# A change to a kernel

A Trainium2 kernel in Tile for eight cores. Each change is traced through the code before it is run; then its result is given, and at the end why.

## The inputs

From the reference program:

~~~python
D_MODEL = 1024
BATCH = 1
SEQ = 512
DEPTH = 1
N_HEADS = 8
HEAD_DIM = 64
ATTN_WIDTH = N_HEADS * HEAD_DIM
MOBA_BLOCK = 256
MOBA_TOPK = 3
Q_CHUNK = 128
POOL_WINDOWS = (2, 4, 8, 16)
N_POOL_GROUPS = len(POOL_WINDOWS)
POOL_WIDTH = D_MODEL // 2
POOL_GROUP_IN = POOL_WIDTH // N_POOL_GROUPS
POOL_GROUP_OUT = D_MODEL // N_POOL_GROUPS
N_BRANCHES = 2
IN_PROJ_WIDTH = 3 * ATTN_WIDTH + POOL_WIDTH + N_BRANCHES * D_MODEL
N_EXPERT_GROUPS = 4
EXPERTS_PER_GROUP = 8
N_EXPERTS = N_EXPERT_GROUPS * EXPERTS_PER_GROUP
TOP_K_INNER = 2
EXPERT_HIDDEN = 256
N_ADA = 6
EPS = 1e-6
kernel_name = "hybrid_moba_pool_hiermoe_adaln"
_drawn_inputs = setup_float32
def setup_float32(seed: int = 0) -> dict:
    key = jax.random.key(0)
    ks = jax.random.split(key, 24)
    f32 = jnp.float32
    L, D = DEPTH, D_MODEL
    def nrm(k, shape, s):
        return jax.random.normal(k, shape, f32) * s
    return {
        "x": nrm(ks[0], (BATCH, SEQ, D), 1.0),
        "c": nrm(ks[1], (BATCH, D), 1.0),
        "w_ada": nrm(ks[2], (L, D, N_ADA * D), 0.5 * D ** -0.5),
        "b_ada": nrm(ks[3], (L, N_ADA * D), 0.01),
        "norm1": 1.0 + nrm(ks[4], (L, D), 0.05),
        "w_in": nrm(ks[5], (L, D, IN_PROJ_WIDTH), D ** -0.5),
        "q_norm": 1.0 + nrm(ks[6], (L, HEAD_DIM), 0.05),
        "k_norm": 1.0 + nrm(ks[7], (L, HEAD_DIM), 0.05),
        "w_attn_up": nrm(ks[8], (L, ATTN_WIDTH, D), ATTN_WIDTH ** -0.5),
        "w_pool": nrm(ks[9], (L, N_POOL_GROUPS, POOL_GROUP_IN, POOL_GROUP_OUT), POOL_GROUP_IN ** -0.5),
        "pool_scale": 1.0 + nrm(ks[10], (L, D), 0.1),
        "w_out": nrm(ks[11], (L, D, D), D ** -0.5),
        "norm2": 1.0 + nrm(ks[12], (L, D), 0.05),
        "w_router_g": nrm(ks[13], (L, D, N_EXPERT_GROUPS), D ** -0.5),
        "b_router_g": nrm(ks[14], (L, N_EXPERT_GROUPS), 0.01),
        "w_router_e": nrm(ks[15], (L, D, N_EXPERTS), D ** -0.5),
        "b_router_e": nrm(ks[16], (L, N_EXPERTS), 0.01),
        "w1": nrm(ks[17], (L, N_EXPERT_GROUPS, EXPERTS_PER_GROUP, D, EXPERT_HIDDEN), D ** -0.5),
        "w3": nrm(ks[18], (L, N_EXPERT_GROUPS, EXPERTS_PER_GROUP, D, EXPERT_HIDDEN), D ** -0.5),
        "w2": nrm(ks[19], (L, N_EXPERT_GROUPS, EXPERTS_PER_GROUP, EXPERT_HIDDEN, D), EXPERT_HIDDEN ** -0.5),
    }
def setup_float32(seed=0):
    import zlib
    import numpy as np
    out = dict(_drawn_inputs(seed))
    spreads = {}
    factors = {'b_ada': 4.5,
     'norm1': 5.324,
     'q_norm': 8.0,
     'k_norm': 8.0,
     'pool_scale': 3.319,
     'norm2': 3.939,
     'b_router_g': 8.0,
     'b_router_e': 8.0}
    for name, (base, spread) in spreads.items():
        noise = np.random.default_rng([zlib.crc32(name.encode()), seed]).standard_normal(out[name].shape)
        drawn = base * np.exp(spread * noise) if base else spread * noise
        out[name] = __import__('jax').numpy.asarray(drawn.astype(out[name].dtype))
    for name, factor in factors.items():
        out[name] = (out[name] * factor).astype(out[name].dtype)
    return out
def setup_inputs():
    return {k: jnp.asarray(v).astype(jnp.bfloat16) for k, v in setup_float32(0).items()}
~~~

## The kernel

This version passes the check below. Parts that the changes do not touch are left out, as marked.

~~~python
import numpy as np
import ml_dtypes
from concourse import mybir
import concourse.bass as bass
F = mybir.dt.float32
BF = mybir.dt.bfloat16
FR = mybir.dt.float32r
H = mybir.dt.float16
ET = mybir.EngineType
U32 = mybir.dt.uint32
ALU = mybir.AluOpType
ACT = mybir.ActivationFunctionType
AX = mybir.AxisListType
ALL = [list(range(8))]
EIGHT = ("core_a", "core_b", "hbm")
EPS = 1e-6
NEG = -1e30
SLOTS = 64
def input_shard_spec():
    grp = ("core_a", "core_b")
    return {
        "w_ada": (None, EIGHT, None),
        "c": (None, EIGHT),
        "w_pool": (None, grp, None, "hbm"),
        "w1": (None, grp, "hbm", None, None),
        "w3": (None, grp, "hbm", None, None),
        "w2": (None, grp, "hbm", None, None),
    }
def _consts():
# ... lines 30 to 55 left out
    return cb.astype(ml_dtypes.bfloat16), cf, tab
def kernel(tc, ins, outs):
    nc = tc.nc
    cbn, cfn, tabn = _consts()
    cb_d = nc.inline_tensor(cbn, name="kc_cb")
    cf_d = nc.inline_tensor(cfn, name="kc_cf")
    tab_d = nc.inline_tensor(tabn, name="kc_tab")
    with tc.sbuf_pool(name="sb", bufs=1) as sb, tc.psum_pool(name="ps", bufs=8) as pp, \
            tc.sbuf_pool(name="mx", bufs=1) as mxp:
        _body(tc, ins, outs, sb, pp, mxp, cb_d, cf_d, tab_d)
def _body(tc, ins, outs, sb, pp, mxp, cb_d, cf_d, tab_d):
    nc = tc.nc
    V, S, G, T, SY = nc.vector, nc.scalar, nc.gpsimd, nc.tensor, nc.sync
    out = outs[0]
    HAND = {ET.PE, ET.Activation, ET.DVE, ET.SP, ET.Pool}
    def st(shape, dt, name, **kw):
        return sb.tile(shape, dt, name=name, **kw)
    def after(a, b):
        tc.add_manual_dep(a.ins, b.ins.name,
                          mybir.DependencyInfo(mybir.DependencyClass.Sync, mybir.DependencyReason.DATA), reason="pace")
    def bank(shape=(128, 512), dt=F, name="bank"):
        return pp.tile(list(shape), dt, name=name, tag="b")
    def bcast(dst, src, pattern, n=None):
        kw = {"repeat": pattern} if " S p" not in pattern.split("->")[0] and "S" not in pattern.split("->")[0] else {"rearrange": pattern}
        with tc.collective(replica_groups=ALL, shared_outs=[dst], sems=1) as cc:
            (recv,) = cc.sems
            inc = cc.remote_dma_broadcast_einops(dst, src, remote_sem=recv, **kw)
            cc.wait_inc(recv, inc, acquire=[dst])
    def warm(n, src, first=None):
        d = bank(name="warm")
        for i in range(n):
            m = T.matmul(d[:], src[:, 0:128], src[:, 0:512], start=True, stop=True)
            if first is not None and i == 0:
                after(m, first)
    ROW = [128, 8, 64]
    kept = {}
    with tc.manual_schedule(engines=HAND):
        pools = _early(**locals())
    _dense(nc, tc, V, S, G, T, SY, st, mxp, bank, bcast, **kept)
    for p in pools:
        p.__exit__(None, None, None)
def _early(tc, ins, outs, sb, pp, mxp, cb_d, cf_d, tab_d, nc, V, S, G, T, SY, out, HAND, st, after, bank, bcast, ROW, warm, kept):
    ea = tc.sbuf_pool(name="ea", bufs=1)
    eap = ea.__enter__()
    e1 = tc.sbuf_pool(name="e1", bufs=1)
    e1p = e1.__enter__()
    def et(shape, dt, name, **kw):
        return eap.tile(shape, dt, name=name, **kw)
    S.preload_act_table_set("natural_log_exp_and_others")
    vecs = et([128, 128], BF, "vecs")
    V.memset(vecs[:], 0.0)
    ccol = st([128, 1], BF, "ccol")
    SY.dma_start(out=ccol[:], in_=ins["c"][0, :].rearrange("(p o) -> p o", o=1))
    wada = e1p.tile([128, 2048], BF, name="wada", offset=0)
    SY.dma_start(out=wada[:, 0:1024], in_=ins["w_ada"][0, :, 0:1024])
    SY.dma_start(out=wada[:, 1024:2048], in_=ins["w_ada"][0, :, 1024:2048])
    cb = st([128, 896], BF, "cb")
    SY.dma_start(out=cb[:, 0:128], in_=cb_d[:, 0:128])
    xt = e1p.tile([128, 4, 1024], BF, name="xt", offset=4096)
    for i in range(4):
        SY.dma_start(out=xt[:, i, :], in_=ins["x"][0, i * 128:(i + 1) * 128, :])
    eva = st([128, 8, 16], F, "eva")
    evb = st([128, 8, 32], F, "evb")
    ada_cc = tc.collective(replica_groups=ALL, shared_outs=[eva[:]], sems=1)
    cc = ada_cc.__enter__()
    G.dma_start(out=vecs[0:48, :], in_=ins["b_ada"][0, :].rearrange("(a b) -> a b", b=128))
    G.dma_start(out=vecs[48:56, :], in_=ins["norm1"][0, :].rearrange("(a b) -> a b", b=128))
    G.dma_start(out=vecs[56:64, :], in_=ins["norm2"][0, :].rearrange("(a b) -> a b", b=128))
    G.dma_start(out=vecs[64:65, 0:64], in_=ins["q_norm"][:, :])
    G.dma_start(out=vecs[64:65, 64:128], in_=ins["k_norm"][:, :])
    G.dma_start(out=cb[:, 128:896], in_=cb_d[:, 128:896])
    ident = cb[:, 0:128]
    maskS = cb[:, 128:256]
    sel24 = cb[0:24, 256:268]
    sel32 = cb[0:32, 288:304]
    onesb = cb[:, 640:768]
    pid = SY.partition_id()
    p2 = pid >> 1
    epsc = st([128, 1], F, "epsc")
    V.memset(epsc[:], EPS)
    onesf = et([128, 128], F, "onesf")
    V.memset(onesf[:], 1.0)
    hb = e1p.tile([128, 128], F, name="hb", offset=24576)
    V.memset(hb[:], 0.0)
    V.memset(hb[0:64, 0:64], 1.0 / 64)
    V.memset(hb[64:128, 64:128], 1.0 / 64)
    onesH = et([128, 128], FR, "onesH")
    ones1 = st([128, 2], FR, "ones1")
    V.tensor_copy(onesH[:], hb[:])
    V.tensor_copy(ones1[:], onesf[:, 0:2])
    p32 = et([128, 528], F, "p32")
    sbt = et([128, 528], F, "sbt")
    V.memset(p32[:, 0:16], 0.0)
    th = st([128, 1], F, "th")
    S.activation(th[:], ccol[:], ACT.Exp, scale=-1.0)
    V.tensor_scalar(th[:], th[:], 1.0, None, op0=ALU.add)
    V.reciprocal(th[:], th[:])
    ca = st([128, 1], F, "ca")
    V.tensor_tensor(ca[:], th[:], ccol[:], op=ALU.mult)
    chl = st([128, 2], BF, "chl")
    V.tensor_copy(chl[:, 0:1], ca[:])
    V.tensor_tensor(chl[:, 1:2], ca[:], chl[:, 0:1], op=ALU.subtract)
    mod = st([128, 48], F, "mod")
    def ada_mm(wada, c0, c1, nm):
        n = c1 - c0
        ps = bank((128, n, 2), F, "adaps")
        for j in range(n):
            T.matmul(ps[:, j, :], wada[:, j * 128:(j + 1) * 128], chl[:], start=True, stop=True)
        return ps
    def ada_sum(ps, nm):
        part = st([128, ps.shape[1]], F, "part" + nm)
        return part, V.tensor_reduce(part[:], ps[:], axis=AX.X, op=ALU.add)
    def ada_recv(every, c0, c1):
        red = V.tensor_reduce(mod[:, c0:c1], every[:].rearrange("p r f -> p f r"), axis=AX.X, op=ALU.add)
        V.tensor_tensor(mod[:, c0:c1], mod[:, c0:c1], badaT[:, c0:c1], op=ALU.add)
        return red
    adaa = ada_mm(wada, 0, 16, "a")
    parta, reda = ada_sum(adaa, "a")
    inc = cc.remote_dma_broadcast_einops(eva[:], parta[:], remote_sem=cc.sems[0], repeat="R p f -> S p R f")
    cc.wait_inc(cc.sems[0], inc, acquire=[eva[:]])
    ada_cc.__exit__(None, None, None)
    win = et([128, 8, 320], BF, "win")
    wi = ins["w_in"]
    def load_win(off, idx, n, o):
        return SY.dma_start(out=win[:, :, o:o + n], in_=wi[0, :, bass.ds(idx * n + off, n)].rearrange("(k p) n -> p k n", p=128))
    after(load_win(0, pid, 64, 0), reda)
    load_win(512, pid, 64, 64)
    load_win(1024, pid, 64, 128)
    load_win(1536, p2, 128, 192)
    tab = st([128, 24], F, "tab")
    SY.dma_start(out=tab[:], in_=tab_d[bass.ds(pid, 1), :].broadcast_to([128, 24]))
    wpl = st([128, 128], BF, "wpl")
    SY.dma_start(out=wpl[:], in_=ins["w_pool"][0, 0, :, :])
    psb = st([128, 1], BF, "psb")
    SY.dma_start(out=psb[:], in_=ins["pool_scale"][0, bass.ds(pid * 128, 128)].rearrange("(p o) -> p o", o=1))
    xo = e1p.tile([64, 1024], BF, name="xo", offset=24576)
    SY.dma_start(out=xo[:], in_=ins["x"][0, bass.ds(pid * 64, 64), :])
    wadb = e1p.tile([128, 4096], BF, name="wadb", offset=16384)
    for i in range(4):
        SY.dma_start(out=wadb[:, i * 1024:1024 + i * 1024], in_=ins["w_ada"][0, :, 2048 + i * 1024:3072 + i * 1024])
    wg = et([128, 8, 256], FR, "wg")
    gpid = G.partition_id()
    def load_gate(q):
        return G.dma_start(out=wg[:, :, q * 128:(q + 1) * 128],
                           in_=wi[0, :, bass.ds(gpid * 128 + 2048 + 1024 * q, 128)].rearrange("(k p) n -> p k n", p=128))
    wup = mxp.tile([128, 8, 1024], BF, name="wup", offset=0)
    upv = ins["w_attn_up"][0, :, :].rearrange("(h d) n -> d h n", d=64)
    for i in range(8):
        SY.dma_start(out=wup[0:64, i, :], in_=upv[:, i, :])
    wr = st([128, 8, 40], BF, "wr")
    br = st([1, 40], BF, "br")
    V.memset(wr[:], 0.0)
    V.memset(br[:], -3e38)
    SY.dma_start(out=wr[:, :, 0:4], in_=ins["w_router_g"][0, :, :].rearrange("(k p) n -> p k n", p=128))
    SY.dma_start(out=wr[:, :, 8:40], in_=ins["w_router_e"][0, :, :].rearrange("(k p) n -> p k n", p=128))
    SY.dma_start(out=br[:, 0:4], in_=ins["b_router_g"][:, :])
    SY.dma_start(out=br[:, 8:40], in_=ins["b_router_e"][:, :])
    wout = mxp.tile([128, 8, 1024], BF, name="wout", offset=16384)
    wov = ins["w_out"][0, :, :].rearrange("(k p) n -> p k n", p=128)
    for i in range(8):
        for h in range(2):
            SY.dma_start(out=wout[:, i, 512 * h:512 * h + 512], in_=wov[:, i, 512 * h:512 * h + 512])
    cf = st([128, 322], F, "cf")
    SY.dma_start(out=cf[:], in_=cf_d[:, :])
    xps = [bank((128, 2, 512), BF, "xp") for _ in range(4)]
    warm(2, wada)
    for i in range(4):
        for k in range(8):
            T.transpose(xps[k // 2][:, k % 2, i * 128:(i + 1) * 128], xt[:, i, k * 128:(k + 1) * 128], ident)
        if i == 2:
            vps = bank((128, 128), BF, "vps")
            T.transpose(vps[:], vecs[:], ident)
    warm(4, xt[:, 0, :])
    ssq = st([128, 4], F, "ssq")
    junk = e1p.tile([128, 1024], BF, name="junk", offset=12288)
    junk2 = e1p.tile([128, 1024], BF, name="junk2", offset=14336)
    S.activation(junk[:], xt[:, 0, :], ACT.Square, accum_out=ssq[:, 0:1])
    S.activation(junk[:], xt[:, 1, :], ACT.Square, accum_out=ssq[:, 1:2])
    V.scalar_tensor_tensor(junk2[:], xt[:, 2, :], 1.0, xt[:, 2, :], op0=ALU.mult, op1=ALU.mult, accum_out=ssq[:, 2:3])
    S.activation(junk[:], xt[:, 3, :], ACT.Square, accum_out=ssq[:, 3:4])
    vt = st([128, 96], F, "vt")
    V.tensor_copy(vt[:], vps[:, 0:96])
    badaT, n1T, n2T = vt[:, 0:48], vt[:, 48:56], vt[:, 56:64]
    gain = st([128, 1], F, "gain")
    V.tensor_scalar(gain[0:64, :], vt[0:64, 64:65], 0.125, None, op0=ALU.mult)
    V.tensor_copy(gain[64:128, :], vt[64:128, 64:65])
    ada_recv(eva, 0, 16)
    A1 = st([128, 8], F, "A1")
    V.scalar_tensor_tensor(A1[:], mod[:, 8:16], 1.0, n1T, op0=ALU.add, op1=ALU.mult)
    hh = et([128, 8, 512], BF, "hh")
    hl = et([128, 8, 512], BF, "hl")
    B1 = st([128, 8, 2], BF, "B1")
    B1g = st([128, 8, 2], FR, "B1g")
    hr = {}
    def widen(eng, k):
        hr[k] = e1p.tile([128, 512], FR, name="hr%d" % k, offset=2048 * ORD.index(k))
        eng.tensor_tensor(hr[k][:], hh[:, k, :], hl[:, k, :], op=ALU.add)
    rc = st([128, 12], F, "rc")
    rc2 = st([128, 2, 12], BF, "rc2")
    lnr = st([128, 4], F, "lnr")
    qk = bank(name="qk")
    pz = bank(name="pz")
    zbp = None
    rcT = et([24, 128], BF, "rcT")
    rsb = et([128, 512], F, "rsb")
    rib = et([128, 512], F, "rib")
    zb = st([128, 4], F, "zb")
    def zcol(ps, o, k, parts):
        for h in parts:
            T.matmul(ps[:], win[:, k, o:o + 128], h[:, k, :], start=(k == 0 and h is hh), stop=(k == 7 and h is hl),
                     skip_group_check=True)
    def zshift(g, o, n):
        for k in range(8):
            T.matmul(zbp[0:n, g, :], win[:, k, o:o + n], B1[:, k, :], start=(k == 0), stop=(k == 7))
        V.tensor_reduce(zb[0:n, g:g + 1], zbp[0:n, g, :], axis=AX.X, op=ALU.add)
    def rows(dst, r0):
        for i in range(4):
            T.matmul(dst[:, i * 128:(i + 1) * 128], sel24[:, r0 + i:r0 + i + 1].to_broadcast([24, 128]), rcT[:], start=True, stop=True)
    vz = bank((128, 4, 64), F, "vz")
    ORD = (0, 2, 4, 6, 1, 3, 5, 7)
    def vcol(k):
        for h in (hh, hl):
            for i in range(4):
                T.matmul(vz[:, i, :], h[:, k, i * 128:(i + 1) * 128], win[:, k, 128:192], start=(k == 0 and i == 0 and h is hh),
                         stop=(k == 7 and h is hl), skip_group_check=True)
    def hi(ps, o, k):
        T.matmul(ps[:], win[:, k, o:o + 128], hh[:, k, :], start=(k == 0), stop=False, skip_group_check=True)
    def lo(ps, o, k):
        T.matmul(ps[:], win[:, k, o:o + 128], hl[:, k, :], start=False, stop=(k == 7), skip_group_check=True)
    for ki, k in enumerate(ORD):
        xk = xps[k // 2][:, k % 2, :]
        S.activation(hh[:, k, :], xk, ACT.Copy, scale=A1[:, k:k + 1])
        if ki in (2, 5):
            xf = e1p.tile([128, 512], F, name="xf%d" % ki, offset={2: 12288, 5: 14336}[ki])
            S.activation(xf[:], xk, ACT.Copy, scale=A1[:, k:k + 1])
            G.tensor_tensor(hl[:, k, :], xf[:], hh[:, k, :], op=ALU.subtract)
            if ki == 2:
                widen(G, ORD[0])
            else:
                load_gate(0)
                load_gate(1)
                widen(G, ORD[1])
                widen(G, ORD[2])
                widen(G, ORD[3])
                widen(G, ORD[4])
        else:
            V.scalar_tensor_tensor(hl[:, k, :], xk, A1[:, k:k + 1], hh[:, k, :], op0=ALU.mult, op1=ALU.subtract)
        hi(qk, 0, k)
        if ki > 0:
            lo(qk, 0, ORD[ki - 1])
        if 2 < ki < 7:
            vcol(ORD[ki - 3])
        if 4 < ki < 7:
            hi(pz, 192, ORD[ki - 5])
        if ki == 6:
            S.copy(rcT[:], rps[:])
        if ki == 3:
            S.activation(lnr[:], ssq[:], ACT.Ln, scale=1.0 / 1024, bias=epsc[:, 0:1])
            S.activation(rc[:, 0:4], lnr[:], ACT.Exp, scale=-0.5)
            S.activation(rc[:, 4:8], lnr[:], ACT.Exp, scale=0.5)
            V.tensor_copy(B1[:, :, 0:1], mod[:, 0:8].unsqueeze(2))
            V.tensor_tensor(B1[:, :, 1:2], mod[:, 0:8].unsqueeze(2), B1[:, :, 0:1], op=ALU.subtract)
            V.tensor_copy(B1g[:, :, 0:1], mod[:, 0:8].unsqueeze(2))
            V.tensor_tensor(B1g[:, :, 1:2], mod[:, 0:8].unsqueeze(2), B1g[:, :, 0:1], op=ALU.subtract)
            V.tensor_scalar(rc[:, 8:12], ssq[:], EPS / 1024, EPS * EPS, op0=ALU.mult, op1=ALU.add)
            V.tensor_copy(rc2[:, 0, :], rc[:])
            V.tensor_tensor(rc2[:, 1, :], rc[:], rc2[:, 0, :], op=ALU.subtract)
        if ki == 5:
            rps = bank((24, 128), BF, "rps")
            T.transpose(rps[:], rc2[:].rearrange("p a b -> p (a b)"), ident)
    zbp = bank((128, 4, 2), F, "zbp")
    for k in range(8):
        T.matmul(zbp[:, 0, :], win[:, k, 0:128], B1[:, k, :], start=(k == 0), stop=(k == 7))
    V.tensor_reduce(zb[:, 0:1], zbp[:, 0, :], axis=AX.X, op=ALU.add)
    rbp = bank(name="rbp")
    rows(rbp, 4)
    S.copy(rib[:], rbp[:])
    vcol(ORD[4])
    vcol(ORD[5])
    lo(qk, 0, 7)
    qf = et([128, 512], F, "qf")
    qsq = et([128, 512], FR, "qsq")
    rq = et([128, 512], F, "rq")
    qkn = et([128, 512], F, "qkn")
# ... lines 340 to 343 left out
    C = [slice(0, 256), slice(256, 512)]
    msq = [bank((128, 256), F, "msq") for _ in range(2)]
    for a in range(2):
        V.scalar_tensor_tensor(qf[:, C[a]], rib[:, C[a]], zb[:, 0:1], qk[:, C[a]], op0=ALU.mult, op1=ALU.add)
        S.activation(qsq[:, C[a]], qf[:, C[a]], ACT.Square)
    widen(V, ORD[6])
    widen(V, ORD[7])
    def msqmm(a):
        for i in range(2):
            T.matmul(msq[a][:, i * 128:(i + 1) * 128], sel24[:, 8 + 2 * a + i:9 + 2 * a + i].to_broadcast([24, 128]), rcT[:],
                     start=(i == 0), stop=False, skip_group_check=True)
        T.matmul(msq[a][:], onesH[:], qsq[:, C[a]], start=False, stop=True, skip_group_check=True)
    def qnorm(a):
        c = C[a]
        S.activation(rq[:, c], msq[a][:], ACT.Ln)
        S.activation(rq[:, c], rq[:, c], ACT.Exp, scale=-0.5)
        V.scalar_tensor_tensor(qkn[:, c], qf[:, c], gain[:, 0:1], rq[:, c], op0=ALU.mult, op1=ALU.mult)
    def qhi(a):
        c = C[a]
        S.copy(K1[64:128, c], qkn[64:128, c])
        S.copy(Lq[0:64, c], qkn[0:64, c])
        return G.tensor_copy(K1[0:64, c], qkn[64:128, c])
    def qlo(a):
        c = C[a]
        V.tensor_tensor(K2[64:128, c], qkn[64:128, c], K1[64:128, c], op=ALU.subtract)
        V.tensor_tensor(Lq[64:128, c], qkn[0:64, c], Lq[0:64, c], op=ALU.subtract)
        V.tensor_copy(K2[0:64, c], K2[64:128, c])
    rbp2 = bank(name="rbp2")
    vcol(ORD[6])
    vcol(ORD[7])
    rows(rbp2, 0)
    S.copy(rsb[:], rbp2[:])
    msqmm(0)
    msqmm(1)
    for k in ORD[2:]:
        hi(pz, 192, k)
    for k in range(8):
        lo(pz, 192, k)
    lag = nc.values_load(tab[0:1, 0:1].bitcast(mybir.dt.int32), engines=(ET.DVE,), min_val=0, max_val=14)
    qnorm(0)
    qnorm(1)
    qhi(0)
    qlo(0)
    kc = qhi(1)
    widen(G, ORD[5])
    for i in range(4):
        S.activation(vx[:, i, :], vz[:, i, :], ACT.Copy, scale=rc[:, i:i + 1])
    S.preload_act_table_set("exp_and_others")
    for i in range(8):
        after(G.tensor_copy(wup[64:128, i, :], wup[0:64, i, :]), kc)
    qlo(1)
    V.tensor_tensor(p32[:, 16:528], pz[:], rsb[:], op=ALU.mult)
    mneg = st([128, 4], F, "mneg")
    den = st([128, 4], F, "den")
    rden = st([128, 4], F, "rden")
    diag = et([128, 4, 128], F, "diag")
    P = et([128, 1280], F, "P")
    POFF = [0, 128, 384, 768]
    pT = [et([128, 384], FR, "pT0"), et([128, 512], FR, "pT1"), et([128, 384], FR, "pT2")]
    PT = {(0, 0): (0, 0), (0, 1): (0, 128), (1, 1): (0, 256), (0, 2): (1, 0), (0, 3): (1, 128), (1, 2): (1, 256), (1, 3): (1, 384),
          (2, 2): (2, 0), (2, 3): (2, 128), (3, 3): (2, 256)}
    at = et([128, 512], BF, "at")
    sps = {}
    def score(i):
        n = 128 * (i + 1)
        ps = sps[i] = bank((128, n), F, "sp")
        T.matmul(ps[:], Lq[:, i * 128:n], K1[:, 0:n], start=True, stop=False)
        T.matmul(ps[:], Lq[:, i * 128:n], K2[:, 0:n], start=False, stop=False)
        T.matmul(ps[:, i * 128:n], ident, maskS, start=False, stop=True)
    def softmax(i):
        n = 128 * (i + 1)
        V.reduce_max(mneg[:, i:i + 1], sps[i][:], axis=AX.X, negate=True)
        S.activation(P[:, POFF[i]:POFF[i] + n], sps[i][:], ACT.Exp, bias=mneg[:, i:i + 1], accum_out=den[:, i:i + 1])
    def recip(i):
        V.reciprocal(rden[:, i:i + 1], den[:, i:i + 1])
        V.tensor_scalar(diag[:, i, :], ident, rden[:, i:i + 1], None, op0=ALU.mult)
    tps = {}
    def turn(i):
        for j in range(i + 1):
            g, c0 = PT[(j, i)]
            if g not in tps:
                tps[g] = bank((128, (384, 512, 384)[g]), F, "tp")
            T.matmul(tps[g][:, c0:c0 + 128], P[:, POFF[i] + 128 * j:POFF[i] + 128 * j + 128], diag[:, i, :], start=True, stop=True)
    avs = {}
    def weigh(a):
        av = avs[a] = bank((64, 256), F, "av")
        n = 2 * a + 2
        for j in range(n):
            lo = max(128 * j, 256 * a)
            g, c0 = PT[(j, lo // 128)]
            w = 256 * a + 256 - lo
            T.matmul(av[:, 256 - w:256], vx[:, j, :], pT[g][:, c0:c0 + w], start=(j == 0), stop=(j == n - 1))
    def attend(a):
        S.activation(at[0:64, C[a]], avs[a][:], ACT.Identity, bias=zb[0:64, 1:2])
        return V.scalar_tensor_tensor(at[64:128, C[a]], avs[a][:], zb[0:64, 1:2], at[0:64, C[a]], op0=ALU.add, op1=ALU.subtract)
    pl = et([128, 512], F, "pl")
    plh = et([128, 512], BF, "plh")
    pll = et([128, 512], BF, "pll")
    def pool_sum():
        V.tensor_tensor_scan(sbt[:, 16:528], p32[:, 16:528], p32[:, bass.ds(lag, 512)], 0.0, op0=ALU.add, op1=ALU.subtract)
    def pool_end():
        V.scalar_tensor_tensor(pl[:, 16:512], sbt[:, 32:528], tab[:, 4:5], p32[:, 32:528], op0=ALU.mult, op1=ALU.subtract)
        V.tensor_tensor(pl[:, 0:16], sbt[:, 16:32], tab[:, 8:24], op=ALU.mult)
        V.tensor_tensor(pl[:, 0:16], pl[:, 0:16], p32[:, 16:32], op=ALU.subtract)
# ... lines 448 to 451 left out
    def gate_lin(q, ps):
        V.tensor_tensor(gpre[:, q, :], ps[:], rsb[:], op=ALU.mult)
    def gate_tanh(q, dst):
        S.activation(dst, gpre[:, q, :], ACT.Tanh, scale=0.5, bias=zbh[:, q:q + 1])
    gaz = bank(name="gaz")
    def gate(q, ps):
        for i, k in enumerate(ORD):
            T.matmul(ps[:], wg[:, k, q * 128:(q + 1) * 128], hr[k][:], start=(i == 0), stop=(i == 7))
# ... lines 460 to 474 left out
    gshs = e1p.tile([2, 256], F, name="gshs", offset=16384)
# ... lines 476 to 498 left out
    V.tensor_tensor(pll[:], pl[:], plh[:], op=ALU.subtract)
    V.tensor_reduce(zb[0:64, 1:2], zbp[0:64, 1, :], axis=AX.X, op=ALU.add)
    V.tensor_scalar(zbh[:], zbp[:, 2:4, 0], 0.5, None, op0=ALU.mult)
    gate_tanh(0, gsend[:, 0, :])
    inc = cc.remote_dma_broadcast_einops(grecv[0][:], gsend[:, 0, :], remote_sem=cc.sems[0], rearrange="R p (S t) -> S p R t")
    gate_lin(1, gpz)
    ada_recv(evb, 16, 48)
    g1 = st([128, 8], F, "g1")
    V.tensor_scalar(g1[:], mod[:, 16:24], 0.5, None, op0=ALU.mult)
    A2 = st([128, 8], F, "A2")
    V.scalar_tensor_tensor(A2[:], mod[:, 32:40], 1.0, n2T, op0=ALU.add, op1=ALU.mult)
    B2s = st([128, 8, 2], BF, "B2s")
    V.tensor_copy(B2s[:, :, 0:1], mod[:, 24:32].unsqueeze(2))
    V.tensor_tensor(B2s[:, :, 1:2], mod[:, 24:32].unsqueeze(2), B2s[:, :, 0:1], op=ALU.subtract)
    m2 = st([128, 2, 2, 8], BF, "m2")
    V.tensor_copy(m2[:, :, 0, :], B2s[:].rearrange("p k q -> p q k"))
    V.tensor_copy(m2[:, 0, 1, :], mod[:, 40:48])
    V.tensor_tensor(m2[:, 1, 1, :], mod[:, 40:48], m2[:, 0, 1, :], op=ALU.subtract)
    weigh(0)
    S.copy(pT[1][:], tps[1][:])
# ... lines 519 to 526 left out
    m2p = bank((32, 128), BF, "m2p")
    T.transpose(m2p[:], m2[:].rearrange("p a b c -> p (a b c)"), ident)
    m2T = st([32, 128], BF, "m2T")
    attend(0)
# ... lines 531 to 533 left out
    S.activation(bpe[:], bp[:], ACT.Copy, scale=psc[:, 0:1])
    V.scalar_tensor_tensor(gsend[:, 1, :], gpre[:, 1, :], 1.0, bpe[:], op0=ALU.add, op1=ALU.mult)
    inca = cc.remote_dma_broadcast_einops(arecv[:], at[:], remote_sem=cc.sems[1], rearrange="R p (S t) -> S p R t")
    incg = cc.remote_dma_broadcast_einops(grecv[1][:], gsend[:, 1, :], remote_sem=cc.sems[2], rearrange="R p (S t) -> S p R t")
# ... lines 538 to 543 left out
    for k in range(8):
        T.transpose(xops[:, k, :], xo[:, k * 128:(k + 1) * 128], ident[0:64, 0:64])
    xoT = st(ROW, F, "xoT")
    S.copy(xoT[:], xops[:])
    brp = bank((128, 40), F, "brp")
    for k in range(8):
        for q in range(2):
            T.matmul(brp[:], B2s[:, k, q:q + 1].to_broadcast([128, 128]), wr[:, k, :], start=(k == 0 and q == 0), stop=False)
    T.matmul(brp[:], onesb[0:1, :], br[:], start=False, stop=True)
    brow = st([128, 40], F, "brow")
    V.tensor_copy(brow[:], brp[:])
    g2r = st([128, 2, 512], F, "g2r")
    warm(2, wout[:, 0, :])
    for hf in range(2):
        gps = bank(name="gps")
# ... lines 559 to 562 left out
    e1.__exit__(None, None, None)
    la = tc.sbuf_pool(name="la", bufs=1, reuse_waits="tile")
    lap = la.__enter__()
    def lt(shape, dt, name, **kw):
        return lap.tile(shape, dt, name=name, **kw)
    w13 = [(lt if e > 1 else st)([128, 2, 8, 256], BF, "w13_%d" % e) for e in range(4)]
    w2 = [(lt if e > 1 else st)([128, 2, 1024], BF, "w2_%d" % e) for e in range(4)]
    def load_expert(e, qs=(0, 1), first=None):
        for q in qs:
            nm = ("w1", "w3")[q]
            for h in range(4):
                ld = SY.dma_start(out=w13[e][:, q, 2 * h:2 * h + 2], in_=ins[nm][0, 0, e, 256 * h:256 * h + 256, :].rearrange("(k p) n -> p k n", p=128))
                if first is not None and h == 0:
                    after(ld, first)
    def load_w2(e, first=None):
        for h in range(4):
            ld = SY.dma_start(out=w2[e][:, h // 2, 512 * (h % 2):512 * (h % 2) + 512], in_=ins["w2"][0, 0, e, 128 * (h // 2):128 * (h // 2) + 128, 512 * (h % 2):512 * (h % 2) + 512])
            if first is not None and h == 0:
                after(ld, first)
    load_expert(0)
    load_w2(0)
# ... lines 584 to 591 left out
def _late(mxp, nc, tc, V, S, G, T, SY, out, st, lt, after, bank, bcast, ROW, ident, onesb, ones1, cb, cf, wup, wout, wr, epsc,
          arecv, grecv, xoT, g1, A2, brow, g2r, B2s, mod, w13, w2, warm, load_expert, load_w2, **_):
    tri2 = cb[:, 384:512]
    islot = cb[:, 512:576]
# ... lines 596 to 613 left out
    PAIR = [slice(2 * m, 2 * m + 2) for m in range(4)]
# ... lines 615 to 617 left out
    def mlo(m):
        c = PAIR[m]
        G.tensor_tensor(ml[:, c], mg[:, c], mh[:, c], op=ALU.subtract)
    def gate2(eng, e, fc):
        w = w2[e][:, fc, :]
        eng.tensor_tensor(w, w, g2r[:].rearrange("p a b -> p (a b)"), op=ALU.mult)
    def gated(m):
        c = PAIR[m]
        V.scalar_tensor_tensor(mg[:, c], grecv[0][:, c], 1.0, bap[m][:], op0=ALU.add, op1=ALU.mult)
    def summed(m):
        c = PAIR[m]
        V.tensor_tensor(mg[:, c], mg[:, c], grecv[1][:, c], op=ALU.add)
        S.copy(mh[:, c], mg[:, c])
    gated(0)
# ... lines 632 to 646 left out
    def proj(n, k):
        for w in (mh, ml):
            T.matmul(mo[n % 4][:, n // 4, :], wout[:, k, n * 128:(n + 1) * 128], w[:, k, :],
                     start=(n < 4 and k == 0 and w is mh), stop=(k == 7 and w is ml), skip_group_check=True)
    for m in range(2):
        for n in range(8):
            for k in (2 * m, 2 * m + 1):
                proj(n, k)
    hc = [mxp.tile([128, 2, 256], BF, name="hc%d" % q, offset=1024 * q) for q in range(4)]
    hs = [mxp.tile([128, 2, 256], BF, name="hs%d" % q, offset=4096 + 1024 * q) for q in range(4)]
# ... lines 657 to 664 left out
    def turned(m):
        for dh in range(2):
            T.transpose(htp[m // 2][dh * 64:dh * 64 + 64, m % 2 * 128:m % 2 * 128 + 128], h2h[:, 4 * dh + m, :], ident)
    def token_rows(c):
        S.activation(ht[c][:], htp[c][:], ACT.Copy, scale=rs2[:, 0:1])
    def logits(m):
        for k in (m, m + 4):
            T.matmul(ms2[:], sq2[:, k].rearrange("p a b -> p (a b)"), onesb[:, 0:2], start=(k == 0), stop=(k == 7))
        for k in (m, m + 4):
            for hf in (0, 64):
                for w in (h2h, h2l):
                    T.matmul(lp[hf:hf + 64, :], w[:, k, :], wr[:, k, :], start=(k == 0 and w is h2h), stop=(k == 7 and w is h2l),
                             skip_group_check=True)
    for m in range(4):
# ... lines 679 to 682 left out
        for n in (m, m + 4):
            V.scalar_tensor_tensor(x2[:, n, :], mo[m][:, n // 4, :], g1[:, n:n + 1], xoT[:, n, :], op0=ALU.mult, op1=ALU.add)
        V.tensor_tensor(xa[:, c], x2[:, c], A2[:, c].unsqueeze(2).to_broadcast([128, 2, 64]), op=ALU.mult)
        S.copy(h2h[:, c], xa[:, c])
# ... lines 687 to 689 left out
        else:
            S.activation(sq2[:, c], xb, ACT.Square)
        if m == 3:
            turned(0)
# ... lines 694 to 701 left out
    tpid = T.partition_id()
    warm(4, xwarm)
    rs2 = st([128, 1], F, "rs2")
    S.activation(rs2[:], ms2[:, 0:1], ACT.Ln, scale=1.0 / 1024, bias=epsc[:, 0:1])
# ... lines 706 to 712 left out
    V.tensor_copy(iotau[:], iota4)
    V.scalar_tensor_tensor(lg[:], lp[:], rs2[:, 0:1], brow[:], op0=ALU.mult, op1=ALU.add)
    gl = lg[:, 0:8]
    g8 = st([128, 8], F, "g8")
    V.max(out=g8[:], in_=gl)
    gi = st([128, 8], U32, "gi")
    V.max_index(out=gi[:], in_max=g8[:], in_values=gl)
# ... lines 720 to 723 left out
    V.scalar_tensor_tensor(el[:], pen[:].unsqueeze(2).to_broadcast([128, 4, 8]), NEG,
                           lg[:, 8:40].rearrange("p (a b) -> p a b", a=4), op0=ALU.mult, op1=ALU.add)
    V.tensor_scalar(gneg[:], g8[:, 0:1], -1.0, None, op0=ALU.mult)
    gex = st([128, 4], F, "gex")
    gsum = st([128, 1], F, "gsum")
    S.activation(gex[:], lg[:, 0:4], ACT.Exp, bias=gneg[:, 0:1], accum_out=gsum[:])
    e8 = st([128, 8], F, "e8")
    elf = el[:].rearrange("p a b -> p (a b)")
    V.max(out=e8[:], in_=elf)
    best = st([128, 8], F, "best")
    V.tensor_reduce(best[:], el[:].rearrange("p a (c e) -> p (a c) e", e=4), axis=AX.X, op=ALU.max)
    pick = st([128, 32], BF, "pick")
    tco = st([128, 8], BF, "tco")
# ... lines 737 to 739 left out
    T.matmul(rko[:], tri2[0:64, :], tco[0:64], start=True, stop=True)
    warm(1, xwarm)
    ex = st([128, 1], F, "ex")
    S.activation(ex[:], e8[:, 0:1], ACT.Exp, scale=-1.0, bias=e8[:, 1:2])
# ... lines 744 to 746 left out
    V.max_index(out=ei[:], in_max=e8[:], in_values=elf)
# ... lines 748 to 755 left out
    cm2 = st([128, 32], F, "cm2")
    V.scalar_tensor_tensor(w12[:, 0:1], ex[:], 1.0, gsum[:], op0=ALU.add, op1=ALU.mult)
    V.reciprocal(w12[:, 0:1], w12[:, 0:1])
    V.tensor_scalar(cm2[:], iota32, eif[:, 1:2], None, op0=ALU.is_equal)
    hp = [bank((128, 2, 256), F, "hp") for _ in range(4)]
    def otm(a, rows):
        return ot[rows, a].rearrange("p r q -> p (r q)")
    def pack(c):
        for a in range(2):
            for dh in range(2):
                rows = slice(dh * 64, dh * 64 + 64)
                T.matmul(hp[2 * c + dh][:, a, :], otm(a, rows), ht[c][rows, :], start=(a == 0), stop=True, skip_group_check=True)
    def of_rows(src, dst):
        wp = bank((128, 2, 32), F, "wcp")
        for a in range(2):
            T.matmul(wp[:, a, :], otm(a, slice(0, 64)), src[0:64, :], start=(a == 0), stop=True, skip_group_check=True)
        return lambda: V.tensor_copy(dst[:], wp[:])
    ic = st([128, 2, 32], BF, "ic")
# ... lines 774 to 776 left out
    pack(1)
    warm(4, xwarm)
    fold()
    def row_send(q):
        (V.tensor_copy if q == 2 else S.copy)(hs[q][:], hp[q][:])
        return cc.remote_dma_broadcast_einops(hc[q][:].rearrange("p a f -> p (a f)"), hs[q][:].rearrange("p a f -> p (a f)"),
                                              remote_sem=cc.sems[q], rearrange="R (S p) f -> S (R p) f")
    def small(dst, src, sem):
        return cc.remote_dma_broadcast_einops(dst[:].rearrange("p a f -> p (a f)"), src[:].rearrange("p a f -> p (a f)"),
                                              remote_sem=cc.sems[sem], rearrange="R (S p) f -> S (R p) f")
    inci = small(ind, ic, 5)
# ... lines 788 to 795 left out
    T.matmul(posp[:, 1, :], onesb[:], ind[:, 0, mine], start=False, stop=True)
    warm(2, xwarm)
    oh = mxp.tile([128, 2, 4, 64], BF, name="oh", offset=28672)
    xg = mxp.tile([128, 8, 256], BF, name="xg", offset=24576)
# ... lines 800 to 803 left out
    V.tensor_tensor(w12[:, 1:2], w12[:, 0:1], ex[:], op=ALU.mult)
    V.scalar_tensor_tensor(cmh[:], cm2[:], w12[:, 1:2], cm[:], op0=ALU.mult, op1=ALU.add)
    b2 = mod[:, 24:32]
    KS = [4 * (q % 2) + 2 * (q // 2) + i for q in range(4) for i in range(2)]
    for n, k in enumerate(KS):
# ... lines 809 to 812 left out
        if n % 2:
            V.tensor_scalar(xg[:, k, :], gb[:], b2[:, k:k + 1], None, op0=ALU.add)
        else:
            S.activation(xg[:, k, :], gb[:], ACT.Identity, bias=b2[:, k:k + 1])
# ... lines 817 to 829 left out
    counts = st([128, 12], F, "counts")
    V.scalar_tensor_tensor(counts[:, 0:4], ind[:, 1, bass.ds(vpid * 4, 4)], 256.0, posp[:, 1, :], op0=ALU.mult, op1=ALU.add)
    V.scalar_tensor_tensor(counts[:, 4:12], tco[:], 64.0, rko[:], op0=ALU.mult, op1=ALU.add)
    V.tensor_scalar(counts[:, 4:12], counts[:, 4:12], 2.0, None, op0=ALU.mult)
    most = st([128, 1], F, "most")
    V.reduce_max(most[:], counts[:], axis=AX.X)
    hid = lt([128, 4, 2, 64], BF, "hid")
    y = lt([128, 2, 2, 512], BF, "y")
    def down(pr):
        for hf in range(2):
            yp = bank(name="yp")
            for q in range(2):
                e = 2 * pr + q
                for fc in range(2):
                    T.matmul(yp[q * 64:q * 64 + 64, :], hid[:, e, fc, :], w2[e][:, fc, hf * 512:(hf + 1) * 512],
                             start=(fc == 0), stop=(fc == 1))
            if pr and hf:
                for c in range(2):
                    S.copy(y[:, pr, hf, c * 256:c * 256 + 256], yp[:, c * 256:c * 256 + 256])
            else:
                (S.copy if hf else V.tensor_copy)(y[:, pr, hf, :], yp[:])
    def up(e):
        ab = bank((128, 2, 2, 64), F, "ab")
        for k in KS:
            for m in range(2):
                for fc in range(2):
                    T.matmul(ab[:, m, fc, :], w13[e][:, m, k, fc * 128:(fc + 1) * 128], xg[:, k, e * 64:e * 64 + 64],
                             start=(k == KS[0] and m == 0 and fc == 0), stop=(k == KS[7]), skip_group_check=True)
        tt = st([128, 2, 64], F, "tt%d" % e)
        S.activation(tt[:], ab[:, 0], ACT.Tanh, scale=0.5)
        V.scalar_tensor_tensor(tt[:], tt[:], 1.0, ab[:, 0], op0=ALU.add, op1=ALU.mult)
        V.tensor_tensor(hid[:, e], tt[:], ab[:, 1], op=ALU.mult)
    up(0)
    up(1)
    etp = bank((128, 2, 64), BF, "etp")
    for a in range(2):
        T.transpose(etp[:, a, :], otm(a, slice(0, 64)), ident[0:64, 0:64])
    et = st([128, 2, 64], BF, "et")
    S.copy(et[:], etp[:])
# ... lines 869 to 888 left out
    part = [mxp.tile([128, 2, 2, 128], BF, name="part%d" % c, offset=16384 + 1024 * c) for c in range(4)]
    precv = [mxp.tile([128, 2, 2, 128], BF, name="precv%d" % c, offset=8192 + 1024 * c) for c in range(4)]
    og = [mxp.tile([128, 8, 256], BF, name="og%d" % c, offset=24576 + 4096 * c) for c in range(2)]
# ... lines 892 to 894 left out
    with tc.collective(replica_groups=ALL, shared_outs=[t[:] for t in precv + og + [mosts]], sems=9) as cc:
# ... lines 896 to 902 left out
        def rows_out(c, pr):
            for a in range(2):
                T.matmul(ops[c][a][:, a], sm[:, pr, a * 128:(a + 1) * 128], y[:, pr, :, c * 128:(c + 1) * 128],
                         start=(pr == 0 and (a == 0 or c in (0, 3))), stop=(pr == 1), skip_group_check=True)
        rows_out(0, 0)
        rows_out(1, 0)
# ... lines 909 to 919 left out
        for c in range(4):
            for w in (x2h, x2l):
                for dh in range(2):
                    T.matmul(fin[c][dh * 64:dh * 64 + 64, :], w[:, dh * 4 + c, :], ident, start=(w is x2h), stop=False, skip_group_check=True)
        for c in range(4):
            cc.wait_inc(sems[c], inc, acquire=[precv[c][:]])
# ... lines 926 to 933 left out
    mostf = st([128, 1], F, "mostf")
    V.reduce_max(mostf[:], mosts[:].rearrange("p r o -> p (r o)"), axis=AX.X)
    mosti = st([128, 1], mybir.dt.int32, "mosti")
    V.tensor_copy(mosti[:], mostf[:])
    for c in range(2):
        SY.dma_start(out=ov[0][:, :, c * 256:(c + 1) * 256], in_=og[c][0:64])
        S.dma_start(out=ov[1][:, :, c * 256:(c + 1) * 256], in_=og[c][64:128])
    return {k: v for k, v in locals().items() if k in ("ht", "ident", "cmh", "x2h", "x2l", "ov", "mosti", "mod", "w13", "w2", "xa", "mg", "mh")}
def _dense(nc, tc, V, S, G, T, SY, st, mxp, bank, bcast, ident, ht, cmh, x2h, x2l, ov, mosti, mod, w13, w2, xa, mg, mh):
    most = nc.values_load(mosti[127:128, 0:1], min_val=0, max_val=512)
    with tc.If(most > SLOTS):
        hg = [mxp.tile([128, 8, 256], BF, name="hg%d" % c, offset=4096 * c) for c in range(2)]
# ... lines 946 to 951 left out
        hT = mxp.tile([128, 8, 512], BF, name="hT", offset=8192)
        for r in range(8):
            for j in range(4):
                tp = bank((128, 128), BF, "dtp")
                T.transpose(tp[:], hg[j // 2][:, r, j % 2 * 128:j % 2 * 128 + 128], ident)
                for dh in range(2):
                    k = dh * 4 + j
                    V.tensor_scalar(hT[:, k, r * 64:(r + 1) * 64], tp[:, dh * 64:dh * 64 + 64], mod[:, 24 + k:25 + k], None, op0=ALU.add)
        hid = mxp.tile([128, 4, 2, 512], BF, name="dhid", offset=24576)
        for e in range(4):
            for fc in range(2):
# ... lines 963 to 967 left out
                S.activation(tt, ab[0][:], ACT.Tanh, scale=0.5)
                V.scalar_tensor_tensor(tt, tt, 1.0, ab[0][:], op0=ALU.add, op1=ALU.mult)
                V.tensor_tensor(hid[:, e, fc, :], tt, ab[1][:], op=ALU.mult)
        part = mxp.tile([128, 8, 512], BF, name="dpart", offset=16384)
        for s in range(8):
            acc = mg[:].rearrange("p a b -> p (a b)")
            for e in range(4):
# ... lines 975 to 981 left out
                else:
                    V.scalar_tensor_tensor(acc, yp[:], cg[:, s, e:e + 1], acc, op0=ALU.mult, op1=ALU.add)
            for dh in range(2):
                rows = slice(dh * 64, dh * 64 + 64)
                V.tensor_scalar(part[rows, s, :], acc[rows], 0.5, None, op0=ALU.mult)
        precv = mxp.tile([128, 8, 512], BF, name="dprecv", offset=8192)
# ... lines 988 to 998 left out
        og = mxp.tile([128, 8, 512], BF, name="dog", offset=24576)
# ... lines 1000 to 1003 left out
~~~

## The check

Each version is built for the chip and then run in the instruction-level simulator with its race detector on. The run must end, and the outputs must be finite and agree with the reference within bounds. A version can fail by a data race, a semaphore race, a deadlock, NaN or inf, wrong values, a read of memory that it has not written, or a refusal by the build. The simulator fills memory that was never written with NaN and refuses most reads of bytes that still belong to an earlier tile. Tile gives a tile its slot at its first write; tiles of one tag take their slots in the order in which the code first writes them, while other ready work may be reordered; a deadlock over slots is found when the kernel is built.

## Change 1, to the kernel above

~~~diff
--- before.py
+++ after.py
@@ -81,12 +81,10 @@
             (recv,) = cc.sems
             inc = cc.remote_dma_broadcast_einops(dst, src, remote_sem=recv, **kw)
             cc.wait_inc(recv, inc, acquire=[dst])
-    def warm(n, src, first=None):
-        d = bank(name="warm")
+    def warm(n, src, d=None):
+        d = d or bank(name="warm")
         for i in range(n):
-            m = T.matmul(d[:], src[:, 0:128], src[:, 0:512], start=True, stop=True)
-            if first is not None and i == 0:
-                after(m, first)
+            T.matmul(d[:], src[:, 0:128], src[:, 0:512], start=True, stop=True)
     ROW = [128, 8, 64]
     kept = {}
     with tc.manual_schedule(engines=HAND):
@@ -102,8 +100,10 @@
     def et(shape, dt, name, **kw):
         return eap.tile(shape, dt, name=name, **kw)
     S.preload_act_table_set("natural_log_exp_and_others")
-    vecs = et([128, 128], BF, "vecs")
-    V.memset(vecs[:], 0.0)
+    zero = e1p.tile([128, 512], BF, name="zero", offset=16384)
+    V.memset(zero[:], 0.0)
+    vecs = et([56, 128], BF, "vecs")
+    vecs2 = et([9, 128], BF, "vecs2")
     ccol = st([128, 1], BF, "ccol")
     SY.dma_start(out=ccol[:], in_=ins["c"][0, :].rearrange("(p o) -> p o", o=1))
     wada = e1p.tile([128, 2048], BF, name="wada", offset=0)
@@ -120,9 +120,9 @@
     cc = ada_cc.__enter__()
     G.dma_start(out=vecs[0:48, :], in_=ins["b_ada"][0, :].rearrange("(a b) -> a b", b=128))
     G.dma_start(out=vecs[48:56, :], in_=ins["norm1"][0, :].rearrange("(a b) -> a b", b=128))
-    G.dma_start(out=vecs[56:64, :], in_=ins["norm2"][0, :].rearrange("(a b) -> a b", b=128))
-    G.dma_start(out=vecs[64:65, 0:64], in_=ins["q_norm"][:, :])
-    G.dma_start(out=vecs[64:65, 64:128], in_=ins["k_norm"][:, :])
+    G.dma_start(out=vecs2[0:8, :], in_=ins["norm2"][0, :].rearrange("(a b) -> a b", b=128))
+    G.dma_start(out=vecs2[8:9, 0:64], in_=ins["q_norm"][:, :])
+    G.dma_start(out=vecs2[8:9, 64:128], in_=ins["k_norm"][:, :])
     G.dma_start(out=cb[:, 128:896], in_=cb_d[:, 128:896])
     ident = cb[:, 0:128]
     maskS = cb[:, 128:256]
@@ -169,6 +169,8 @@
         red = V.tensor_reduce(mod[:, c0:c1], every[:].rearrange("p r f -> p f r"), axis=AX.X, op=ALU.add)
         V.tensor_tensor(mod[:, c0:c1], mod[:, c0:c1], badaT[:, c0:c1], op=ALU.add)
         return red
+    wb = bank(name="warm")
+    warm(8, zero, wb)
     adaa = ada_mm(wada, 0, 16, "a")
     parta, reda = ada_sum(adaa, "a")
     inc = cc.remote_dma_broadcast_einops(eva[:], parta[:], remote_sem=cc.sems[0], repeat="R p f -> S p R f")
@@ -217,31 +219,37 @@
             SY.dma_start(out=wout[:, i, 512 * h:512 * h + 512], in_=wov[:, i, 512 * h:512 * h + 512])
     cf = st([128, 322], F, "cf")
     SY.dma_start(out=cf[:], in_=cf_d[:, :])
+    vps = bank((128, 128), BF, "vps")
+    wb2 = bank(name="warm")
     xps = [bank((128, 2, 512), BF, "xp") for _ in range(4)]
-    warm(2, wada)
+    warm(3, wada, wb2)
     for i in range(4):
         for k in range(8):
             T.transpose(xps[k // 2][:, k % 2, i * 128:(i + 1) * 128], xt[:, i, k * 128:(k + 1) * 128], ident)
+        if i == 1:
+            T.transpose(vps[:, 0:56], vecs[:], ident[0:56, 0:56])
+            warm(1, xt[:, 0, :], wb2)
         if i == 2:
-            vps = bank((128, 128), BF, "vps")
-            T.transpose(vps[:], vecs[:], ident)
-    warm(4, xt[:, 0, :])
+            warm(2, xt[:, 0, :], wb2)
+    warm(2, xt[:, 0, :], wb2)
+    T.transpose(vps[:, 64:73], vecs2[:], ident[0:9, 0:9])
     ssq = st([128, 4], F, "ssq")
     junk = e1p.tile([128, 1024], BF, name="junk", offset=12288)
-    junk2 = e1p.tile([128, 1024], BF, name="junk2", offset=14336)
+    junk2 = e1p.tile([128, 1024], F, name="junk2", offset=20480)
     S.activation(junk[:], xt[:, 0, :], ACT.Square, accum_out=ssq[:, 0:1])
     S.activation(junk[:], xt[:, 1, :], ACT.Square, accum_out=ssq[:, 1:2])
-    V.scalar_tensor_tensor(junk2[:], xt[:, 2, :], 1.0, xt[:, 2, :], op0=ALU.mult, op1=ALU.mult, accum_out=ssq[:, 2:3])
-    S.activation(junk[:], xt[:, 3, :], ACT.Square, accum_out=ssq[:, 3:4])
-    vt = st([128, 96], F, "vt")
-    V.tensor_copy(vt[:], vps[:, 0:96])
+    S.activation(junk[:], xt[:, 2, :], ACT.Square, accum_out=ssq[:, 2:3])
+    G.tensor_tensor(junk2[:], xt[:, 3, :], xt[:, 3, :], op=ALU.mult)
+    vt = st([128, 65], F, "vt")
+    V.tensor_copy(vt[:, 0:56], vps[:, 0:56])
     badaT, n1T, n2T = vt[:, 0:48], vt[:, 48:56], vt[:, 56:64]
+    ada_recv(eva, 0, 16)
+    A1 = st([128, 8], F, "A1")
+    V.scalar_tensor_tensor(A1[:], mod[:, 8:16], 1.0, n1T, op0=ALU.add, op1=ALU.mult)
+    V.tensor_copy(vt[:, 56:65], vps[:, 64:73])
     gain = st([128, 1], F, "gain")
     V.tensor_scalar(gain[0:64, :], vt[0:64, 64:65], 0.125, None, op0=ALU.mult)
     V.tensor_copy(gain[64:128, :], vt[64:128, 64:65])
-    ada_recv(eva, 0, 16)
-    A1 = st([128, 8], F, "A1")
-    V.scalar_tensor_tensor(A1[:], mod[:, 8:16], 1.0, n1T, op0=ALU.add, op1=ALU.mult)
     hh = et([128, 8, 512], BF, "hh")
     hl = et([128, 8, 512], BF, "hl")
     B1 = st([128, 8, 2], BF, "B1")
@@ -307,8 +315,10 @@
             vcol(ORD[ki - 3])
         if 4 < ki < 7:
             hi(pz, 192, ORD[ki - 5])
-        if ki == 6:
+        if ki == 7:
             S.copy(rcT[:], rps[:])
+        if ki == 2:
+            V.tensor_reduce(ssq[:, 3:4], junk2[:], axis=AX.X, op=ALU.add)
         if ki == 3:
             S.activation(lnr[:], ssq[:], ACT.Ln, scale=1.0 / 1024, bias=epsc[:, 0:1])
             S.activation(rc[:, 0:4], lnr[:], ACT.Exp, scale=-0.5)
~~~

### Trace

1. The hunks, in order.
 - `warm` loses `first` and gains an optional tile `d`.
 - `zero` [128,512] BF goes into e1p at 16384. `vecs` shrinks to 56 rows without its memset, and `vecs2` [9,128] is new.
 - The norm2, q_norm and k_norm loads move to `vecs2`.
 - Bank `wb` and `warm(8, zero, wb)` come before `ada_mm`.
 - `vps` and `wb2` are taken before `xps`, and the vector transpose is split in two.
 - `junk2` becomes [128,1024] F at 20480. The square of token block 3 moves to GpSimd, and block 2 moves to ScalarE.
 - `vt` becomes 65 wide and is filled by two copies; `gain` comes after `A1`.
 - The `rcT` copy moves to `ki == 7`, and a reduce into `ssq[:, 3:4]` is added at `ki == 2`.

2. `warm`. All printed calls pass two arguments or a tile as the third; none uses `first=`. Calls in left-out lines cannot be seen. `d or bank(...)` needs a tile to count as true, and no printed line suggests otherwise. `zero` is 512 wide, so `src[:, 0:512]` fits and is fully written by `V.memset(zero[:], 0.0)`.

3. Vector rows. `vecs[0:48]` and `vecs[48:56]` cover all 56 rows, so the dropped memset leaves nothing unwritten. `vecs2[0:8]` and both halves of row 8 cover all 9 rows. The transposes use 56x56 and 9x9 identities and fill `vps` columns 0..55 and 64..72. The copies put 0..55 into `vt[:, 0:56]` and 64..72 into `vt[:, 56:65]`. Hence `n2T` is norm2 and column 64 holds q_norm on partitions 0..63 and k_norm on 64..127, as `gain` expects. The nine-column transpose has an odd count; the Trainium skill's PSUM page says a 2-byte transpose then zeroes the half-word after the last element, here column 73, which nobody reads. The first half is unharmed.

4. Banks, eight slots of tag "b". First writes: `wb`, `adaps`, `wb2`, four `xp`, `vps`: eight tiles. `qk`, `pz`, `vz`, `rps` then need four frees. `wb` ends with the warm matmuls, `adaps` with `reda`, `wb2` with the last warm, `vps` with the copy into `vt[:, 56:65]`. None of those readers needs `qk` or a later bank. The bank question ends without a cycle. `rps`, held until `ki == 7`, is freed by a ScalarE copy that waits only for the transpose at `ki == 5`.

5. `rcT` is first read by `rows(rbp, 4)`, after the loop, so the copy at `ki == 7` still precedes it in dependence. `ssq[:, 3:4]` is written at `ki == 2`, before `ACT.Ln` reads all of `ssq` at `ki == 3`. The GpSimd multiply has both inputs and its output in SBUF, which is legal, and its fp32 squares sum to the same quantity as before.

6. e1p bytes per partition. `wada` is [0,4096), `xt` [4096,12288), `junk` [12288,14336), `zero` [16384,17408), `hb`/`xo` from 24576. `wadb` is [128,4096] BF at 16384: 8192 bytes, [16384,24576). The new `junk2` is 1024*4 = 4096 bytes at 20480: [20480,24576). Before the change, `junk2` was [14336,16384), clear of `wadb`. Now it lies wholly within the upper half of `wadb`.

7. `zero` against `wadb`: the readers of `zero` are the eight matmuls on `wb`, ahead of `adaa` on PE. The `wadb` loads come after `after(load_win(0, pid, 64, 0), reda)` on SP, and `reda` needs `adaa`. So `zero` can be released before `wadb` takes its bytes.

8. `junk2` against `wadb`: can both live there? The code writes `wadb` by four SP loads, and later writes `junk2` by `G.tensor_tensor(junk2[:], xt[:, 3, :], xt[:, 3, :], op=ALU.mult)`. The reader of `wadb` is in left-out lines, but the printed code from its load through `lo(qk, 0, 7)` has no gap and no read of it. `ada_recv(evb, 16, 48)` comes much later. So on PE the read comes after the whole `ki` loop.

9. Follow that order with `wadb` placed first. The `junk2` write must wait for the release of `wadb`, hence for PE's later matmuls. `manual_schedule(engines=HAND)` names all five engines, so each keeps its code order. On GpSimd, behind the multiply, stands `G.tensor_tensor(hl[:, k, :], xf[:], hh[:, k, :], ...)` for ki=2, k=4. At ki=3 PE issues `lo(qk, 0, ORD[2])`, which reads `hl[:, 4, :]`. PE cannot pass it, so it never reaches the `wadb` matmuls. On VectorE, the `ki == 2` reduce also waits for `junk2`, stopping `rc` and everything behind it. The circle is closed: GpSimd multiply → `wadb` release → PE → `hl` → GpSimd.

10. Could `junk2` take the bytes first instead? Then the `wadb` loads would wait for the reduce at `ki == 2`; SP holds only `wup`, `wr`, `wout` and the like behind them, and the loop needs none of those. That order would be free of a cycle. It requires the GpSimd multiply to be placed before SP reaches `wadb`. The multiply needs `xt[:, 3, :]`, the last of four 256 KiB loads after `wada`; SP's gate is `reda`, which needs only `wada`, `ccol` and short matmuls and VectorE work. Between the gate and `wadb` stand four `win` loads, `tab`, `wpl`, `psb` and `xo`. `wadb` is earlier in the code and its gate tends to open before the last `xt` block lands, so it is the more likely to be placed first, though the builder's exact ordering is not printed.

11. Weighing. The vector split, the banks, the moved copy and the sums hold. The only serious place is `junk2` at 20480 inside a `wadb` that is already allocated in code order and read only after the loop. The forecast is a slot deadlock found at the build; a pass remains possible only if the scheduler gives `junk2` its bytes before `wadb`.

Verdict before the run: it deadlocks (chance of passing: 30 in 100).

### Result

The version deadlocked.

~~~text
concourse.bass_interp.DeadlockException: Deadlock detected!
Tile junk2_303 (needed by I-307, InstTensorTensor from kernel.py::242) is waiting for a slot of tag 'offset=20480 bytes=4096 bufs=1 align_bytes=32' of pool 'e1' (bufs=1); live tiles on the bytes of that tag's free slots: wadb_209.
If tiles on the same bytes must be live at the same time, give one of them other bytes, for example with offset= or a larger ring window.
Core 0, ins I-342, InstTensorTensor from kernel.py::299 deadlocked waiting for instruction I-307, InstTensorTensor from kernel.py::242 to start in instruction I-342
Core 0, ins I-344, InstTensorTensor from kernel.py::260 deadlocked waiting for instruction I-342, InstTensorTensor from kernel.py::299 to start in instruction I-344
Core 0, ins I-347, InstTensorReduce from kernel.py::321 deadlocked waiting for instruction I-307, InstTensorTensor from kernel.py::242 to complete in instruction I-347
Core 0, ins I-349, InstTensorScalarPtr from kernel.py::310 deadlocked waiting for instruction I-347, InstTensorReduce from kernel.py::321 to start in instruction I-349
Core 0, ins I-351, InstMatmult from kernel.py::292 deadlocked waiting for instruction I-342, InstTensorTensor from kernel.py::299 to complete in instruction I-351
Core 0, ins I-352, InstMatmult from kernel.py::287 deadlocked waiting for instruction I-351, InstMatmult from kernel.py::292 to start in instruction I-352
Core 0, ins I-353, InstMatmult from kernel.py::287 deadlocked waiting for instruction I-352, InstMatmult from kernel.py::287 to start in instruction I-353
Core 0, ins I-354, InstMatmult from kernel.py::287 deadlocked waiting for instruction I-352, InstMatmult from kernel.py::287 to start in instruction I-354
Core 0, ins I-355, InstMatmult from kernel.py::287 deadlocked waiting for instruction I-352, InstMatm
~~~

## Trying a fix

Steps 8 and 9 found it: I-307 is the GpSimd multiply waiting for `junk2_303` at 20480 under `wadb_209`; I-342 is the `hl` subtraction, I-347 the reduce, I-351 the `lo` matmul. The message is cut. The squares need bytes free until the reduce; `P`, written only in `softmax`, has them.

~~~diff
--- before.py
+++ after.py
@@ -236,9 +236,9 @@
     ssq = st([128, 4], F, "ssq")
     junk = e1p.tile([128, 1024], BF, name="junk", offset=12288)
-    junk2 = e1p.tile([128, 1024], F, name="junk2", offset=20480)
+    P = et([128, 1280], F, "P")
     S.activation(junk[:], xt[:, 0, :], ACT.Square, accum_out=ssq[:, 0:1])
     S.activation(junk[:], xt[:, 1, :], ACT.Square, accum_out=ssq[:, 1:2])
     S.activation(junk[:], xt[:, 2, :], ACT.Square, accum_out=ssq[:, 2:3])
-    G.tensor_tensor(junk2[:], xt[:, 3, :], xt[:, 3, :], op=ALU.mult)
+    G.tensor_tensor(P[:, 0:1024], xt[:, 3, :], xt[:, 3, :], op=ALU.mult)
     vt = st([128, 65], F, "vt")
     V.tensor_copy(vt[:, 0:56], vps[:, 0:56])
@@ -319,5 +319,5 @@
             S.copy(rcT[:], rps[:])
         if ki == 2:
-            V.tensor_reduce(ssq[:, 3:4], junk2[:], axis=AX.X, op=ALU.add)
+            V.tensor_reduce(ssq[:, 3:4], P[:, 0:1024], axis=AX.X, op=ALU.add)
         if ki == 3:
             S.activation(lnr[:], ssq[:], ACT.Ln, scale=1.0 / 1024, bias=epsc[:, 0:1])
@@ -408,5 +408,4 @@
     rden = st([128, 4], F, "rden")
     diag = et([128, 4, 128], F, "diag")
-    P = et([128, 1280], F, "P")
     POFF = [0, 128, 384, 768]
     pT = [et([128, 384], FR, "pT0"), et([128, 512], FR, "pT1"), et([128, 384], FR, "pT2")]
~~~

`P` has its own bytes in pool `ea`, so the multiply no longer waits for `wadb`, and no byte is added. The first `softmax` write waits for the `ki == 2` reduce, which stands far earlier and needs nothing from `softmax`. The 1024 fp32 squares fit in the 1280 columns. The remaining risks are a fault the deadlock hid, such as the nine-column transpose, and an unseen use of `P`; neither looks likely. Chance of passing: 85 in 100.

The patched version passed the check.

The run confirms that separate bytes end the deadlock and that nothing it hid fails the check; the patched version was not run on a chip. The patch cures the fault and keeps the fp32 squares on GpSimd. It adds one order, the first softmax write of `P` after the reduce, which engine order already gives in effect. That `P` is "written only in `softmax`" holds for the printed lines and was a guess about the left-out ones.

## Why change 1 failed

The rule that decides the case is that of tiles placed by offset: where they overlap, Tile keeps their first writes in program order, each waiting for the last use of the tiles written earlier on its bytes. The message shows the wait for a slot, and the settled behaviour of Tile gives the order, so `wadb`, loaded earlier in the code, had to come first.

Before the change `junk2` was BF at 14336, [14336,16384), clear of `wadb`, and needed no such wait.

On a chip. The build stops while the instructions are being ordered, so no program exists and nothing reaches a chip.

The trace in hindsight. The forecast was right. Steps 6, 8 and 9 decided it, and they hold.

Step 10 left open which tile is placed first. Program order of the first writes settles that: `wadb` comes first whatever loads land early, so the cycle did not depend on timing, and the pass that steps 10 and 11 kept possible was not.

Step 10 also has a false statement: the gate `reda` "needs only `wada`, `ccol` and short matmuls and VectorE work". It needs ScalarE too: `S.activation(th[:], ccol[:], ACT.Exp, scale=-1.0)` feeds `ca`, then `chl`, the moving operand of `ada_mm`.

Step 8 rests on left-out lines for where `wadb` is read. The printed part of the message names `wadb_209` as live but shows no instruction that reads it, so the last link of the circle, from PE back to the release of `wadb`, is inferred from the code order. The patched version passed with the vector split, the banks and the moved copy left in place, which agrees with steps 3, 4 and 5, though no run tested one of them alone.

To carry over. When a scratch tile at a fixed offset is moved or widened, add up its byte range against every tile in that pool. Of two tiles that overlap, the one first written later in program order waits for the last use of the earlier one. Check that this last use does not itself wait, through engine order or data, for work that needs the later tile.
